# A change to a kernel

A Trainium2 kernel in raw Bass. Each change is traced through the code before it is run; then its result is given, and at the end why.

## The inputs

From the reference program:

~~~python
D_MODEL = 1024
BATCH = 1
SEQ = 256
DEPTH = 2
N_MIXERS = 2
MLA_HEADS = 8
MLA_Q_RANK = 384
MLA_KV_RANK = 256
MLA_NOPE_DIM = 128
MLA_ROPE_DIM = 64
MLA_V_DIM = 128
ROPE_THETA = 10000.0
MOBA_HEADS = 8
MOBA_HEAD_DIM = D_MODEL // MOBA_HEADS
MOBA_BLOCK = 256
MOBA_TOP_K = 3
REL_BUCKETS = 32
REL_MAX_DISTANCE = 1024
D_FF = 4 * D_MODEL
Q_BLOCK = 128
RMS_EPS = 1e-6
N_MLA_LAYERS = (DEPTH + 1) // 2
N_MOBA_LAYERS = DEPTH // 2
DEPTH_2 = 1
GRID_W = 64
CTX_LEN = 256
EPS = 1e-6
NA_HEADS = 8
HEAD_DIM = 64
NA_WIDTH = NA_HEADS * HEAD_DIM
NA_ROWS = 8
NA_COLS = 16
SSD_HEADS = 8
SSD_HEAD_DIM = 64
SSD_WIDTH = SSD_HEADS * SSD_HEAD_DIM
SSD_GROUPS = 2
SSD_STATE = 128
SSD_CONV = 3
SSD_CHUNK = 128
GN = SSD_GROUPS * SSD_STATE
XBC_WIDTH = SSD_WIDTH + 2 * GN
MIX_WIDTH = NA_WIDTH + SSD_WIDTH
IN_WIDTH = 3 * NA_WIDTH + SSD_WIDTH + XBC_WIDTH + 2 * SSD_HEADS
D_FF_2 = 2816
FFN_CONV = 3
_drawn_inputs = setup_inputs
def setup_inputs(seed=0):
    out = dict(first_inputs(seed))
    for name, value in second_inputs(seed + 1).items():
        if name != "x":
            out[name + "_2"] = value
    return out
def setup_inputs(seed=0):
    import zlib
    import numpy as np
    out = dict(_drawn_inputs(seed))
    spreads = {}
    factors = {'mla_q_a_norm': 5.154,
     'mla_kv_a_norm': 3.461,
     'mla_q_nope_norm': 5.835,
     'mla_q_rope_norm': 8.0,
     'mla_k_nope_norm': 7.248,
     'mla_k_rope_norm': 8.0,
     'moba_q_norm': 8.0,
     'moba_k_norm': 8.0,
     'ctx_2': 5.284,
     'ada_b_2': 4.563,
     'norm1_w_2': 3.671,
     'rpb_2': 8.0,
     'ssd_conv_b_2': 57.518,
     'a_log_2': 3.469,
     'ssd_d_2': 64.0,
     'ssd_norm_w_2': 5.502,
     'norm2_w_2': 3.37,
     'ffn_conv_b_2': 35.345}
    for name, (base, spread) in spreads.items():
        noise = np.random.default_rng([zlib.crc32(name.encode()), seed]).standard_normal(out[name].shape)
        drawn = base * np.exp(spread * noise) if base else spread * noise
        out[name] = __import__('jax').numpy.asarray(drawn.astype(out[name].dtype))
    for name, factor in factors.items():
        out[name] = (out[name] * factor).astype(out[name].dtype)
    return out
~~~

## The kernel

This version passes the check below. Parts that the changes do not touch are left out, as marked.

~~~python
import math
from contextlib import ExitStack
import numpy as np
import concourse.bass as bass
from concourse import mybir
F32 = mybir.dt.float32
F32R = mybir.dt.float32r
I32 = mybir.dt.int32
ALU = mybir.AluOpType
ACT = mybir.ActivationFunctionType
AX = mybir.AxisListType
P = 128
T = 256
D = 1024
KD = D // P
EPS = 1e-6
H = 8
QR, KVR, NOPE, ROPE, VD = 384, 256, 128, 64, 128
FF = 4096
BUCKETS = 32
# ... lines 21 to 24 left out
NEG = -1e30
SLOT = 2048
# ... lines 27 to 35 stand in the diff
        out[name] = at
        at += n
    out[None] = at
    return out
CA, RA, KA = starts(COLS), starts(ROWS), starts(CONSTS)
# ... lines 41 to 44 left out
def alternate(steps):
    seq = [(0, 0), (0, 1), (1, 0)]
    for s in range(1, steps):
# ... lines 48 to 54 stand in the diff
def plan():
    small, at = {}, 0
    for name, n in SMALL:
        small[name] = at
# ... lines 59 to 89 left out
MLPS = {"mlp0": "d0", "mlp1": "d1"}
GC, GU, RELEASED, SU = plan()
# ... lines 92 to 104 left out
def window_order():
# ... lines 106 to 114 left out
    for kind, i in seq:
        if kind != "O":
            units[(kind, i)] = n
            n += 1
    return seq, units
def spread(ap, at, n):
# ... lines 121 to 128 stand in the diff
        def sem(name):
            return stack.enter_context(nc.semaphore(name))
        raw = sbuf("raw", [P, 2, SLOT])
        split = sbuf("split", [P, 2, 2, SLOT], F32R)
        acts = sbuf("acts", [P, 2, 2, 2048], F32R)
        x = sbuf("x", [P, 2, D])
        work = sbuf("work", [P, 6144])
        bias = sbuf("bias", [P, 4096])
        gates = sbuf("gates", [P, 2, D])
        arena = sbuf("arena", [P, 14336])
        cols = sbuf("cols", [P, CA[None]])
        rows = sbuf("rows", [P, RA[None]])
        consts = sbuf("consts", [P, KA[None]])
# ... lines 142 to 148 stand in the diff
        sc = sbuf("sc", [P, 2, 8])
        ps = [stack.enter_context(nc.psum_tensor(f"bank{i}", [P, 512], F32)) for i in range(8)]
        def col(name, a=0, n=None):
            n = COLS[name] - a if n is None else n
            return cols[:, CA[name] + a:CA[name] + a + n]
        def row(name, a=0, n=None):
            n = ROWS[name] - a if n is None else n
            return rows[:, RA[name] + a:RA[name] + a + n]
        def const(name, a=0, n=None):
            n = CONSTS[name] - a if n is None else n
            return consts[:, KA[name] + a:KA[name] + a + n]
# ... lines 160 to 169 left out
        ident = const("ident")
        q0 = view(arena, 0, 2, H * 192)
        kv = view(arena, 3072, 2, H * 256)
        qnT = view(arena, 7168, H, T)
        knT = view(arena, 9216, H, T)
        qpT = view(arena, 11264, 4, T)
# ... lines 176 to 182 stand in the diff
        relu_t = view(arena, 0, 2, 512)
        square_t = view(arena, 1024, 2, 512)
        ctx = view(work, 0, 2, D)
        nqk = view(arena, 0, 2, 2 * NA)
# ... lines 187 to 201 left out
        select = arena[0:16, 0:2048]
# ... lines 203 to 206 left out
        gact = view(arena, 1024, 2, T)
        prod_t = view(arena, 2048, 2, T)
# ... lines 209 to 220 stand in the diff
        def act_pair(which, k, a, n):
            return tuple(acts[:, which, p, k * T + a:k * T + a + n] for p in range(2))
        x_in_sb = sem("x_loaded")
        ctx_in_sb = sem("ctx_loaded")
        params_in, consts_in_sb = sem("params_loaded"), sem("consts_loaded")
        select_in_sb = sem("select_loaded")
        rpb_loaded = sem("rpb_loaded")
        w_loaded = [sem(f"w_loaded{i}") for i in range(2)]
        hi_ready, lo_ready = sem("w_hi_ready"), sem("w_lo_ready")
        gemm_ready, down_used = sem("gemm_ready"), sem("chunk_used")
        out_hi, hidden_hi, glu_taps = sem("head_out_hi_ready"), sem("hidden_hi_ready"), sem("glu_outer_taps")
        down_loaded = [sem(f"glu_down_loaded{i}") for i in range(2)]
# ... lines 233 to 239 stand in the diff
        dve_step, pool_step = sem("dve_step"), sem("pool_step")
        normed = sem("rows_normed")
        x_normed = [sem(f"x_normed{t}") for t in range(2)]
        x_added, x_sq = sem("gated_product_added"), sem("x_squares_summed")
        latents_normed, heads_normed = sem("latents_normed"), sem("heads_normed")
        sq_ready, sq_used = sem("squares_ready"), sem("squares_used")
        angles, rotations = sem("angles_ready"), sem("rotations_ready")
        max_ready, exp_done, probs_ready = sem("max_ready"), sem("exp_done"), sem("probs_ready")
        silu_c, squared = sem("silu_c"), sem("relu_squared")
        ada_in = [sem(f"ada_in{i}") for i in range(2)]
        ada_used, ctx_terms = sem("ada_used"), sem("ctx_terms")
        means_ready, roots_ready = sem("means_ready"), sem("roots_ready")
        conv_mid, conv_act = sem("conv_centre"), sem("conv_activated")
        sp_abs, sp_exp, sp_u, sp_ln = (sem("softplus_" + n) for n in ("abs", "exp", "one_plus", "ln"))
        a_exp, dA_ready, ecum_ready = sem("a_exp"), sem("dA_ready"), sem("exp_cum")
        xw_ready, seg_exp = sem("xw_ready"), sem("seg_exp")
        w_mat, y_used, nqk_ready = sem("mask_matrix_ready"), sem("mask_matrix_used"), sem("nqk_rotated")
        glu_mid, glu_act = sem("glu_centre"), sem("glu_activated")
        out_ready, stored = sem("out_ready"), sem("stored")
        def gbank(u):
            return ps[u % 4]
        def sbank(u):
            return ps[4 + u % 4]
        def gemm_out(eng, u, i=None):
            eng.wait_ge(gemm_ready, u + 1 if i is None else 4 * i + (u + 1))
        def gemm_gone(eng, u):
            eng.wait_ge(gemm_free[u % 4], u // 4 + 1)
        def small_out(eng, u):
            eng.wait_ge(small_ready, u + 1)
        def small_gone(eng, u):
            eng.wait_ge(small_free[u % 4], u // 4 + 1)
# ... lines 271 to 273 left out
            def step(self, ins):
                ins.then_inc(self.sem, 1)
                self.n += 1
            def settle(self):
                self.eng.wait_ge(self.sem, self.n + self.turn)
# ... lines 279 to 285 left out
        def released(eng, c, i=None, per=0):
            kind, value = RELEASED[c]
# ... lines 288 to 301 left out
        def _(sp):
            sp.dma_start(x[:, :, :], x_in).then_inc(x_in_sb, 16)
            def load(name, j, i=None, pitch=0):
                c = GC[name] + j
                w, at = weights[name], j
# ... lines 307 to 348 left out
            def load_down(step, i=None):
                if i is not None or step >= 2:
                    sp.wait_ge(down_lo, step - 1 if i is None else 4 * i + (step - 1))
# ... lines 352 to 374 left out
        def _(pool):
            pool.memset(half[:, :], -0.5).then_inc(pool_step, 1)
            pool.wait_ge(pool_step, 1)
            def roots(first, last):
                for n in range(first, last):
# ... lines 380 to 402 stand in the diff
            roots(7, 9)
            for n in range(8):
# ... lines 405 to 407 left out
                pool.dma_start(bias[:, 2048 * u:2048 * u + 2048], weights["ada"][n + 2]).then_inc(ada_in[u], 16)
                acc, t = part[:, 12 + n // 2, :], [ctx_term(n, kk) for kk in range(4)]
                sums = [(t[0], t[0], t[1]), (t[2], t[2], t[3])] + ([(t[0], t[0], t[2]), (acc, acc, t[0])] if n % 2
                                                                   else [(acc, t[0], t[2])])
                for m, (dst, a, b) in enumerate(sums):
                    if m > 1:
                        pool.wait_ge(pool_step, CTX0 + 7 * (n // 2) + 3 * (n % 2) + m)
                    pool.tensor_tensor(dst, a, b, ALU.add).then_inc(pool_step, 1)
# ... lines 416 to 422 left out
        def _(pe):
            def small_start(u):
                if u >= 4:
                    pe.wait_ge(small_free[u % 4], u // 4)
            def gemm_start(u, i=None):
                if u >= 4:
                    pe.wait_ge(gemm_free[u % 4], u // 4 if i is None else i + u // 4)
            def weights_in(c, i=None, pitch=0):
                pe.wait_ge(lo_ready, c + 1 if i is None else pitch * i + (c + 1))
# ... lines 432 to 452 left out
            def rows_units(c, u, kts, width, piece, lhs, group=1, i=None, pitch=0):
                pieces = range(0, width, piece)
                for g in range(group):
                    weights_in(c + g, i, pitch)
                    w = slot(c + g, kts, width)
                    for m, a in enumerate(pieces):
                        for t in range(len(lhs)):
                            n = u + len(lhs) * m + t
                            if g == 0:
                                gemm_start(n, i)
                            for k in range(kts):
                                ins = product(gbank(n)[:, 0:piece], lhs[t](kts * g + k),
                                              tuple(p[:, k, a:a + piece] for p in w),
                                              g == 0 and k == 0, g == group - 1 and k == kts - 1)
                            if g == group - 1:
                                ins.then_inc(gemm_ready, 1)
                    if g < group - 1:
                        ins.then_inc(down_used, 1)
            def rows_gemm(name, chunks, kts, width, piece, lhs, group=1):
                per = len(lhs) * (width // piece)
                for j in range(0, chunks, group):
                    rows_units(GC[name] + j, GU[name] + per * (j // group), kts, width, piece, lhs, group)
            def rows_of(which, kts=0):
                return [lambda k, t=t: act_pair(which, kts + k, t * P, P) for t in range(2)]
# ... lines 477 to 484 left out
            def mlp(name, steps, tiles, turns, after=None):
                c0, u0, d0 = GC[name], GU[name], SU[MLPS[name]]
                seq = alternate(steps)
                def up(n, s, i=None):
                    weights_in(c0 + n, i, 8)
                    cols_unit(c0 + n, u0 + s, (0, 1), (0, 0), i)
                def down(n, s, i=None):
                    weights_in(c0 + n, i, 8)
                    pe.wait_ge(act_lo, LO0[name] + s + 1 if i is None else 4 * i + (LO0[name] + s + 1))
                    w = slot(c0 + n, tiles, D)
                    for half_ in range(2):
                        for t in range(2):
                            for k in range(tiles):
                                kt = (s % 2) * 2 + k
                                ins = product(sbank(d0 + 2 * half_ + t)[:, :], act_pair(1, kt, t * P, P),
                                              tuple(p[:, k, 512 * half_:512 * half_ + 512] for p in w),
                                              i is None and s == 0 and k == 0,
                                              i is None and s == steps - 1 and k == tiles - 1)
                            if i is None and s == steps - 1:
                                ins.then_inc(small_ready, 1)
                    if i is not None or s < steps - 1:
                        ins.then_inc(down_used, 1)
                for n in range(3):
                    if n == 2:
                        for u in range(d0, d0 + 4):
                            small_start(u)
                    (down if seq[n][0] else up)(n, seq[n][1])
                with pe.Fori(0, turns) as i:
                    for n in range(3, 11):
                        (down if seq[n][0] else up)(n, seq[n][1], i)
                for n in range(3 + 8 * turns, len(seq)):
# ... lines 516 to 521 stand in the diff
                    if kind == "S":
                        small_start(u)
                        scores(u, h)
                    elif kind == "P":
# ... lines 526 to 528 left out
                    else:
                        small_gone(pe, SU[name] + unit_c[("P", h)])
                        small_start(u)
                        pt = att[:, 2048 + 1024 * (h % 2):2048 + 1024 * (h % 2) + 384]
# ... lines 533 to 542 stand in the diff
                                    for a, f in enumerate(fs) for t in range(2)])
            for n in range(3):
                small_gone(pe, SU["cT"] + n)
            rows_gemm("mla_uq", 4, 3, 384, 384, rows_of(1))
# ... lines 547 to 561 left out
            def scores0(u, h):
# ... lines 563 to 567 left out
                pe.matmul(b[:, T:384], qpT[a:a + 64, h // 2, 0:P], kpT[a:a + 64, 0:P], start=False, stop=True)\
                    .then_inc(small_ready, 1)
# ... lines 570 to 794 left out
            d0 = SU["d2"]
# ... lines 796 to 798 left out
            def down(s, i=None):
                pe.wait_ge(act_lo, LO0["glu"] + s + 1 if i is None else 4 * i + (LO0["glu"] + s + 1))
                pe.wait_ge(down_lo, s + 1 if i is None else 4 * i + (s + 1))
                at = 2 * (s % 2)
                for half_ in range(2):
                    for t in range(2):
# ... lines 805 to 807 left out
                        if i is None and s == KF2 - 1:
                            ins.then_inc(small_ready, 1)
# ... lines 810 to 816 left out
            with pe.Fori(0, 5) as i:
                for s in range(1, 5):
                    up(s + 1, i)
                    down(s, i)
# ... lines 821 to 829 stand in the diff
                    return act.activation(out_, in_, ACT.Copy)
                return act.activation(out_, in_, ACT.Copy, scale=scale)
            def split_hi(c, i=None, pitch=0):
                loads = 16 * (c // 2 + 1)
                act.wait_ge(w_loaded[c % 2], loads if i is None else 8 * pitch * i + loads)
                n = chunk_width(c)
                copy(split[:, c % 2, 0, 0:n], raw[:, c % 2, 0:n]).then_inc(hi_ready, 1)
# ... lines 837 to 841 left out
            def empty(u, dst, n=512, scale=None, a=0):
                gemm_out(act, u)
                src = gbank(u)[:, a:a + n]
                copy(dst, src, scale).then_inc(gemm_free[u % 4], 1)
            def small_empty(u, dst, n=512, scale=None):
                small_out(act, u)
                copy(dst, sbank(u)[:, 0:n], scale).then_inc(small_free[u % 4], 1)
# ... lines 849 to 852 left out
            def pair_empty(u, dst, scale=None):
                small_out(act, u)
                copy(dst, halves(u), scale).then_inc(small_free[u % 4], 1)
# ... lines 856 to 871 left out
            def norm_second_tile(root):
                act.wait_ge(roots_ready, root)
                copy(xn[:, 1, :], x[:, 1, :], stat[:, 1:2]).then_inc(x_normed[1], 1)
# ... lines 875 to 880 left out
            def mlp(name, steps, turns, hidden, beside=None, peel=0):
                c0, seq = GC[name], alternate(steps)
                def chunk(n, i=None):
                    used(c0 + n, i, 8)
                    if not seq[n][0]:
                        hidden(seq[n][1], i)
                    if beside:
                        beside(n, i)
                for n in range(3 + 8 * peel):
                    chunk(n)
                with act.Fori(peel, turns) as i:
                    for n in range(3, 11):
# ... lines 893 to 912 stand in the diff
                    k = 2 * n + f
                    ins = copy(acts[:, 1, 0, k * T:(k + 1) * T], sbank(SU["cT"] + n)[:, f * T:(f + 1) * T],
                               col("c_norm", k, 1))
                ins.then_inc(act_hi, 1)
            used(GC["mla_in"] + 3)
            n = 0
            for name, dst, each, per in (("mla_uq", q0, 192, 2), ("mla_ukv", kv, 256, 4)):
                for m in range(8):
                    u, t, p = GU[name] + m, m % 2, m // 2
                    if m % per == 0 and (name, m) != ("mla_ukv", 4):
# ... lines 923 to 928 left out
                    sq = att[:, 512 * (n % 2):512 * (n % 2) + 2 * w].rearrange("p (a b) -> p a b", a=2)
                    act.activation(sq, src, ACT.Square).then_inc(sq_ready, 1)
                    copy(dst[:, t, 2 * each * p:2 * each * (p + 1)], gbank(u)[:, 0:2 * each])\
                        .then_inc(gemm_free[u % 4], 1)
                    n += 1
            small_empty(SU["kpe"], kpT, T)
            for n in range(4):
                pair_empty(SU["qn"] + n, pair(qnT, n), col("q_nope"))
            for n in range(4):
                pair_empty(SU["kn"] + n, pair(knT, n), col("k_nope"))
            for n in range(2):
                pair_empty(SU["qp"] + n, pair(qpT, n))
            used(GC["mla_ukv"] + 1)
            def causal_attention(name, count):
                def probabilities(h):
                    b = h % 2
                    act.wait_ge(max_ready, count + h + 1)
                    for tile, a, n in ((1, 0, 256), (0, 256, 128)):
                        ins = act.activation(att[:, 1024 + 512 * b + a:1024 + 512 * b + a + n],
                                             att[:, 512 * b + a:512 * b + a + n], ACT.Exp,
                                             bias=stat[:, 56 + 2 * b + tile:57 + 2 * b + tile],
# ... lines 950 to 954 left out
                def head_out(h):
                    u = SU[name] + unit_c[("O", h)]
                    small_out(act, u)
                    copy(acts[:, 1, 0, h * T:(h + 1) * T], sbank(u)[:, 0:T]).then_inc(out_hi, 1)
                for h in range(H + 2):
                    if h < H:
                        probabilities(h)
                    if h >= 2:
# ... lines 963 to 983 stand in the diff
                    act.activation(relu_t[:, s % 2, :], gbank(u)[:, :], ACT.Relu).then_inc(gemm_free[u % 4], 1)
                    act.wait_ge(gemm_free[u % 4], u // 4 + 1 if i is None else i + (u // 4 + 1))
                    hi = acts[:, 1, 0, 512 * (s % 2):512 * (s % 2) + 512]
                    if name == "mlp0":
                        act.activation(hi, relu_t[:, s % 2, :], ACT.Square).then_inc(hidden_hi, 1)
                        return
                    act.activation(square_t[:, s % 2, :], relu_t[:, s % 2, :], ACT.Square).then_inc(squared, 1)
                    act.wait_ge(squared, s + 1 if i is None else 4 * i + (s + 1))
                    copy(hi, square_t[:, s % 2, :]).then_inc(hidden_hi, 1)
                mlp(name, 16, 3, hidden, beside, peel)
            project_to_x("mla_o")
# ... lines 995 to 1007 stand in the diff
                    used(c0 + j, i, 4)
# ... lines 1009 to 1058 left out
            for j in range(4):
# ... lines 1060 to 1062 left out
                for n in (2 * j, 2 * j + 1):
                    u, y, m = conv_units[n]
                    gemm_out(act, u)
                    act.activation(y, gbank(u)[:, 0:m], ACT.Identity, scale=col("conv_w", 3 * n + 1, 1),
                                   bias=col("conv_b", n, 1)).then_inc(conv_mid, 1)
# ... lines 1068 to 1103 left out
            for i in range(2 * H + 1):
                if i < 2 * H:
                    u = SU["na"] + unit_w[("S", i)]
                    act.wait_ge(max_ready, 2 * H + i + 1)
                    act.activation(att[:, 1024 + 512 * (i % 2):1536 + 512 * (i % 2)], sbank(u)[:, :], ACT.Exp,
                                   bias=stat[:, 56 + i % 2:57 + i % 2], accum_out=stat[:, 60 + i % 2:61 + i % 2])\
# ... lines 1110 to 1158 left out
        def _(v):
            st = Steps(v, dve_step)
            step, settle = st.step, st.settle
            roots = []
# ... lines 1163 to 1228 left out
            def scaled_lo(name, n, k0, tiles, gain, hi):
                u = SU[name] + n
                v.wait_ge(act_hi, hi)
                for a in range(tiles):
                    at = (k0 + a) * T
# ... lines 1234 to 1239 left out
            def add_units(units, ns, small=False, gate=None):
# ... lines 1241 to 1253 left out
                if gate is not None:
                    for n in ns:
                        half, t = n // 2, n % 2
                        dst = x[:, t, 512 * half:512 * (half + 1)]
                        v.tensor_tensor(dst, dst, att[:, 512 * n:512 * (n + 1)], ALU.add).then_inc(x_added, 1)
# ... lines 1259 to 1265 left out
            def mlp(name, steps, turns, per, hidden, beside=None, peel=0, after=None):
                c0, seq = GC[name], alternate(steps)
                def chunk(n, i=None):
                    used(c0 + n, i, 8)
                    if not seq[n][0]:
                        hidden(seq[n][1], i)
                    if beside:
                        beside(n, i)
                for n in range(3 + 8 * peel):
                    chunk(n)
                with v.Fori(peel, turns) as i:
                    st.enter(i, per, peel)
                    for n in range(3, 11):
                        chunk(n, i)
                st.leave(turns - peel)
                for n in range(3 + 8 * turns, len(seq) - 1):
# ... lines 1282 to 1295 stand in the diff
                step(v.tensor_scalar(ang[:, 32 * t:32 * t + 32], const("inv_freq"), posf[:, t:t + 1], None, ALU.mult))
            settle()
            step(v.tensor_scalar(turns, ang, 1.0 / (2 * math.pi), MAGIC, ALU.mult, ALU.add))
# ... lines 1299 to 1308 left out
            step(v.tensor_scalar(sines, ang, pi32, -pi32, ALU.min, ALU.max))
            settle()
            step(v.scalar_tensor_tensor(cosines, sines, -1.0, sines, ALU.mult, ALU.min))
# ... lines 1312 to 1317 stand in the diff
            for s_, (a, n) in enumerate(widths):
                for t in range(2):
# ... lines 1320 to 1332 left out
                step(v.scalar_tensor_tensor(kp[t], kp[t], stat[:, 6 + t:7 + t], row("k_rope"), ALU.mult, ALU.mult))
# ... lines 1334 to 1349 left out
            for n in range(16):
# ... lines 1351 to 1365 left out
                at = (8 if n < 8 else 40) + 8 * t + 2 * p
# ... lines 1367 to 1376 left out
            qp = qh[:, :, NOPE:192]
            step(v.tensor_tensor(qp, qp, spread(stat[:, 24:40], 1, ROPE), ALU.mult))
            settle()
            step(v.tensor_tensor(qp, qp, spread(row("q_rope"), 0, 16), ALU.mult))
# ... lines 1381 to 1397 left out
            def causal_attention(name, scale, bias_of, count):
# ... lines 1399 to 1418 left out
                def head_lo(h):
                    u = SU[name] + unit_c[("O", h)]
                    v.wait_ge(out_hi, count + h + 1)
                    v.tensor_tensor(acts[:, 1, 1, h * T:(h + 1) * T], sbank(u)[:, 0:T],
                                    acts[:, 1, 0, h * T:(h + 1) * T].bitcast(F32), ALU.subtract)\
                        .then_inc(small_free[u % 4], 1)
# ... lines 1425 to 1436 left out
            def square_relu(name):
                def hidden(s, i=None):
                    u, b = GU[name] + s, s % 2
                    if name == "mlp0":
                        v.wait_ge(gemm_free[u % 4], u // 4 + 1 if i is None else i + (u // 4 + 1))
                        step(v.tensor_tensor(square_t[:, b, :], relu_t[:, b, :], relu_t[:, b, :], ALU.mult))
                        settle()
                    v.wait_ge(hidden_hi, HID0[name] + s + 1 if i is None else 4 * i + (HID0[name] + s + 1))
                    v.tensor_tensor(acts[:, 1, 1, 512 * b:512 * b + 512], square_t[:, b, :],
# ... lines 1446 to 1481 stand in the diff
                    for m in range(j - 1, j + 1) if j % 2 else ():
                        v.wait_ge(sq_ready, 4 * i + (17 + m))
                        sq = att[:, 512 * (m % 2):512 * (m % 2) + 512].rearrange("p (a b) -> p a b", a=4)
                        v.tensor_reduce(stat[:, bass.ds(8 * i + (8 + 16 * (m % 2) + 4 * (m // 2)), 4)], sq, AX.X,
                                        ALU.add).then_inc(sq_used, 1)
# ... lines 1487 to 1491 left out
            for t in range(2):
                used(GC["qkv"] + 9 + t)
                qk = qkv[:, t, 0:2 * D].rearrange("p (h d) -> p h d", d=P)
                ins = v.tensor_tensor(qk, qk, spread(stat[:, 8 + 16 * t:24 + 16 * t], 1, P), ALU.mult)
                if t:
                    ins.then_inc(heads_normed, 1)
# ... lines 1498 to 1504 stand in the diff
            cols_out("m1", col("mlp_norm", 8, 8))
            used(GC["moba_o"] + 3)
# ... lines 1507 to 1509 left out
            def ada_half(n, i=None):
# ... lines 1511 to 1513 left out
                chunk, half_ = (n - 3) // 2, (n - 3) % 2
                v.wait_ge(ada_in[half_], 64 * k + 16 * (chunk + 1))
# ... lines 1516 to 1613 left out
            grid = const("grid")
# ... lines 1615 to 1664 left out
            for g in range(2):
# ... lines 1666 to 1668 left out
                upto, since = const("upto", 0, P), const("since", P, P)
# ... lines 1670 to 1746 left out
                step(v.tensor_tensor(heads(yrow[:, t, :]), heads(xsr[:, t, :]), spread(row("ssd_d"), 1, 64), ALU.mult))
# ... lines 1748 to 1820 left out
def t5_thresholds():
    n = np.arange(1, 4096)
    exact = BUCKETS // 2
    large = exact + (np.log(n.astype(np.float32) / np.float32(exact)) / np.float32(math.log(1024 / exact))
                     * np.float32(BUCKETS - exact)).astype(np.int32)
    bucket = np.where(n < exact, n, np.minimum(large, BUCKETS - 1))
    return np.array([0] + [n[bucket >= b][0] for b in range(1, BUCKETS)], np.float32)
def constants():
    i = np.arange(P)
    upto = (i[:, None] <= i[None, :]).astype(np.float32)
    one = np.ones((P, P), np.float32)
    c = np.zeros((P, KA[None]), np.float32)
    def put(name, a):
        c[:, KA[name]:KA[name] + CONSTS[name]] = a
# ... lines 1835 to 1842 left out
    tok = np.arange(T)
    freqs = np.float32(10000.0) ** (-np.arange(16, dtype=np.float32) / np.float32(16))
    ang = np.concatenate([(tok // 64).astype(np.float32)[:, None] * freqs, (tok % 64).astype(np.float32)[:, None] * freqs], 1)
# ... lines 1846 to 1852 stand in the diff
def kernel(**inputs):
    import concourse.bacc as bacc
# ... lines 1855 to 1864 left out
    def mlp(layer):
        parts = (chunks(g["mlp_w_in"][layer], KD, 256), chunks(g["mlp_w_out"][layer], 2, D))
        return np.stack([parts[down][step] for down, step in alternate(FF // 256)])
    ada = g["ada_w_2"][0].reshape(2, 4, P, 12, 512).transpose(3, 0, 2, 1, 4).reshape(24, P, 2048)
    weights = {
# ... lines 1870 to 1881 left out
    col = {
# ... lines 1883 to 1890 left out
        "fconv_w": g["ffn_conv_w_2"][0].reshape(3, KF2, P).transpose(2, 1, 0).reshape(P, 3 * KF2),
        "fconv_b": tiles(g["ffn_conv_b_2"]), "ssd_norm": tiles(g["ssd_norm_w_2"]),
# ... lines 1893 to 1899 stand in the diff
    wide = np.full((H, 15, 64 + 127), NEG, np.float32)
    wide[:, :, 48:79] = rpb
    col_start = np.clip(np.arange(64) - 8, 0, 48)
# ... lines 1903 to 1905 left out
        per_w[w, :, :, a:a + 16] = wide[:, :, 63 - w + a:63 - w + a + 16]
    rpb_l = np.empty((2, 64, 2, H, 4, 64), np.float32)
# ... lines 1908 to 1920 stand in the diff
    nc = bacc.Bacc("TRN2", target_bir_lowering=False, num_devices=1)
    arrays = {}
    def dram(name, a):
        arrays[name] = a
# ... lines 1925 to 1934 stand in the diff
~~~

## The check

Each version is built for the chip and then run in the instruction-level simulator with its race detector on. The run must end, and the outputs must be finite and agree with the reference within bounds. A version can fail by a data race, a semaphore race, a deadlock, NaN or inf, wrong values, a read of memory that it has not written, or a refusal by the build. The simulator fills memory that was never written with NaN and refuses most reads of bytes that still belong to an earlier tile.

## Change 1, to the kernel above

~~~diff
--- before.py
+++ after.py
@@ -27,9 +27,10 @@
 MAGIC = 12582912.0
 COLS = dict(attn_norm=16, mlp_norm=16, c_norm=5, q_nope=1, k_nope=1, moba_q=1, moba_k=1, norm1=8, norm2=8,
             ada_cols=32, conv_w=24, conv_b=8, fconv_w=3 * KF2, fconv_b=KF2, ssd_norm=4, c=8, c_ctx=8)
-ROWS = dict(q_rope=ROPE, k_rope=ROPE, table=BUCKETS * H, dt_bias=16, a_log=16, ssd_d=8)
-CONSTS = dict(ident=128, upto=256, since=256, after=128, before=128, ones=128, causal=384, grid=128, inv_freq=32,
-              thresholds=32)
+ROWS = dict(q_rope=ROPE, k_rope=ROPE, dt_bias=16, a_log=16, ssd_d=8)
+CONSTS = dict(ident=128, upto=256, since=256, after=128, before=128, ones=128, causal=384, grid=128, inv_freq=32)
+T5ROWS = 8
+T5N = T5ROWS * 384
 def starts(sizes):
     at, out = 0, {}
     for name, n in sizes.items():
@@ -48,7 +49,7 @@
         seq += [(0, s + 1)] if s + 1 < steps else []
         seq.append((1, s))
     return seq
-SMALL = [("h0", 4), ("cT", 3), ("kpe", 1), ("qn", 4), ("kn", 4), ("qp", 2), ("att0", 24), ("m0", 4), ("d0", 4),
+SMALL = [("t5a", 6), ("h0", 4), ("t5b", 18), ("cT", 3), ("kpe", 1), ("qn", 4), ("kn", 4), ("qp", 2), ("att0", 24), ("m0", 4), ("d0", 4),
          ("h1", 4), ("q1", 4), ("k1", 4), ("att1", 24), ("m1", 4), ("d1", 4), ("hx", 4), ("dtrow", 1),
          ("cum", 1), ("cumcol", 1), ("later", 1), ("xsrow", 5), ("state", 2), ("cb", 2),
          ("nq", 2), ("nk", 2), ("na", 32), ("seg", 8), ("yoff", 4), ("yT", 2), ("m2", 4), ("d2", 4)]
@@ -121,8 +122,8 @@
     dims = [list(x) for x in ap.ap]
     dims.insert(1 + at, [0, n])
     return bass.AP(ap.tensor, ap.offset, dims)
-def program(nc, weights, x_in, ctx_in, cols_in, rows_in, consts_in, select_in, pos_col_in, pos_row_in, rpb_in, gates_dram,
-            final_dram, out):
+def program(nc, weights, x_in, ctx_in, cols_in, rows_in, consts_in, select_in, pos_col_in, t5_pos_in, t5_cols_in, rpb_in, gates_dram,
+            final_dram, t5_dram, out):
     with ExitStack() as stack:
         def sbuf(name, shape, dt=F32):
             return stack.enter_context(nc.sbuf_tensor(name, shape, dt))
@@ -142,7 +143,9 @@
         stat = sbuf("stat", [P, 384])
         half = sbuf("half", [P, 48])
         posc = sbuf("posc", [P, 2], I32)
-        posr = sbuf("posr", [P, T], I32)
+        post = sbuf("post", [P, 448], I32)
+        t5c = sbuf("t5c", [P, 66])
+        t5w = sbuf("t5w", [P, 2, 32], F32R)
         posf = sbuf("posf", [P, 2])
         rot = sbuf("rot", [P, 2, 2, 32])
         adac = sbuf("adac", [P, 80])
@@ -176,7 +179,7 @@
         kpT = view(arena, 12288, T)
         kpe2 = view(arena, 12544, 2, 128)
         proj = view(arena, 7168, 2, 704)
-        dist, deltas = bias[:, 3072:3456], bias[:, 3840:4096]
+        posb, t5d = bias[:, 3072:3520], bias[:, 3776:3808]
         qkv = view(arena, 0, 2, 3 * D)
         q1T = view(arena, 6144, H, T)
         k1T = view(arena, 8192, H, T)
@@ -209,12 +212,12 @@
         final = arena[:, 8192:8192 + D]
         raw_down = view(arena, 4096, 2, D)
         split_down = acts[:, 1, :, 1024:2048]
-        def above(b):
-            return bias[:, 3456:3840] if b % 2 else arena[:, 12032:12416]
-        def t5_term(b, h):
-            at = 8192 + 384 * (5 * (b % 2) + h - 3)
-            return arena[:, at:at + 384]
-        CTX0 = 5 * (BUCKETS - 1) + 1
+        def t5_ind(b):
+            return acts[:, 1, :, :].rearrange("p a b -> p (a b)")[:, 0:T5N]
+        def t5_rows(b):
+            at = 8576 if b % 2 else 0
+            return arena[0:32, at:at + T5N]
+        CTX0 = 1
         def ctx_term(n, kk):
             at = (12288 if n % 2 else 2048) + 512 * kk
             return arena[:, at:at + 512]
@@ -233,7 +236,8 @@
         down_hi, down_lo, glu_used = sem("glu_down_hi"), sem("glu_down_lo"), sem("glu_down_used")
         act_hi, act_lo = sem("activation_hi_ready"), sem("activation_lo_ready")
         final_in, gates_in = sem("final_loaded"), sem("gates_loaded")
-        t5_start, t5_above, t5_terms = sem("t5_started"), sem("t5_above"), sem("t5_terms")
+        t5_pos_sb, t5_inds, t5_evicted = sem("t5_params_loaded"), sem("t5_indicators"), sem("t5_evicted")
+        t5_stored, t5_bias_in = sem("t5_rows_stored"), sem("t5_bias_loaded")
         gemm_free = [sem(f"gemm_free{i}") for i in range(4)]
         small_ready = sem("small_ready")
         small_free = [sem(f"small_free{i}") for i in range(4)]
@@ -380,23 +384,7 @@
                     a, b = ROOTS[n]
                     pool.wait_ge(means_ready, n + 1)
                     pool.tensor_tensor(stat[:, a:b], stat[:, a:b], half[:, 0:b - a], ALU.pow).then_inc(roots_ready, 1)
-            roots(0, 5)
-            pool.wait_ge(t5_start, 1)
-            def add_terms(b, i=None):
-                pool.wait_ge(t5_terms, b if i is None else 2 * i + b)
-                for h in range(3, H):
-                    acc = bias[:, 384 * h:384 * (h + 1)]
-                    pool.tensor_tensor(acc, acc, t5_term(b, h), ALU.add).then_inc(pool_step, 1)
-            with pool.Fori(0, (BUCKETS - 4) // 2) as i:
-                add_terms(1, i)
-                pool.wait_ge(pool_step, 10 * i + 6)
-                add_terms(2, i)
-                pool.wait_ge(pool_step, 10 * i + 11)
-            roots(5, 6)
-            for b in range(BUCKETS - 3, BUCKETS):
-                add_terms(b)
-                pool.wait_ge(pool_step, 5 * b + 1)
-            roots(6, 7)
+            roots(0, 7)
             pool.wait_ge(small_ready, SU["att1"] + 24)
             for j in range(2):
                 pool.dma_start(bias[:, 2048 * j:2048 * j + 2048], weights["ada"][j]).then_inc(ada_in[j], 16)
@@ -516,6 +504,14 @@
                     (down if seq[n][0] else up)(n, seq[n][1])
                     if after:
                         after(n)
+            def t5_products(b):
+                pe.wait_ge(t5_inds, b + 1)
+                for n in range(6):
+                    u = SU["t5b"] + 6 * (b - 1) + n if b else SU["t5a"] + n
+                    ind = t5_ind(b)[:, 512 * n:512 * (n + 1)]
+                    small_start(u)
+                    pe.matmul(sbank(u)[0:32, :], t5w[:, 0, :], ind, start=True, stop=False)
+                    pe.matmul(sbank(u)[0:32, :], t5w[:, 1, :], ind, start=False, stop=True).then_inc(small_ready, 1)
             def causal_attention(name, scores, value, count):
                 for kind, h in seq_c:
                     u = SU[name] + unit_c[(kind, h)]
@@ -533,10 +529,14 @@
                         pe.matmul(sbank(u)[:, 0:T], value(0, h), pt[:, 0:T], start=True, stop=False)
                         pe.matmul(sbank(u)[:, P:T], value(1, h), pt[:, T:384], start=False, stop=True)\
                             .then_inc(small_ready, 1)
+            t5_products(0)
             pe.wait_ge(consts_in_sb, 16)
             rows_to_cols("h0")
             pe.wait_ge(act_lo, LO["h0"])
-            rows_gemm("mla_in", 4, 4, 352, 352, rows_of(0), 2)
+            for j in range(2):
+                rows_units(GC["mla_in"] + 2 * j, GU["mla_in"] + 2 * j, 4, 352, 352, rows_of(0), 2)
+                t5_products(1 + j)
+            t5_products(3)
             pe.wait_ge(latents_normed, 1)
             for n, fs in enumerate(((0, 1), (2, 3), (4,))):
                 flip(SU["cT"] + n, [(T * a + P * t, proj[:, t, f * P:(f + 1) * P])
@@ -821,9 +821,11 @@
             down(KF2 - 1)
         @block.scalar
         def _(act):
+            act.dma_start(post[:, :], t5_pos_in).then_inc(t5_pos_sb, 16)
+            act.dma_start(t5c[:, :], t5_cols_in).then_inc(t5_pos_sb, 16)
             act.dma_start(consts[:, :], consts_in).then_inc(consts_in_sb, 16)
             for dst, src in ((cols[:, :], cols_in), (rows[:, :], rows_in),
-                             (posc[:, :], pos_col_in), (posr[:, :], pos_row_in)):
+                             (posc[:, :], pos_col_in)):
                 act.dma_start(dst, src).then_inc(params_in, 16)
             def copy(out_, in_, scale=None):
                 if scale is None:
@@ -893,20 +895,40 @@
                         chunk(n, i)
                 for n in range(3 + 8 * turns, len(seq) - 1):
                     chunk(n)
+            def t5_evict(b):
+                for n in range(6):
+                    u = SU["t5b"] + 6 * (b - 1) + n if b else SU["t5a"] + n
+                    small_out(act, u)
+                    if b >= 2 and n == 0:
+                        act.wait_ge(t5_stored, 16 * (b - 1))
+                    act.activation(t5_rows(b)[:, 512 * n:512 * (n + 1)], sbank(u)[0:32, :], ACT.Identity,
+                                   bias=t5c[0:32, 65:66]).then_inc(small_free[u % 4], 1)
+            def t5_store(b):
+                for n in range(6):
+                    small_gone(act, SU["t5b"] + 6 * (b - 1) + n if b else SU["t5a"] + n)
+                act.dma_start(t5_dram[:, T5N * b:T5N * (b + 1)], t5_rows(b)).then_inc(t5_stored, 16)
+            act.wait_ge(t5_pos_sb, 32)
+            t5_evict(0)
             split_hi(0)
             split_hi(1)
+            t5_store(0)
             cols_hi("h0")
-            act.wait_ge(params_in, 64)
+            act.wait_ge(params_in, 48)
             act.activation(sc[:, :, :], col("c", 0, 16).rearrange("p (a b) -> p a b", a=2), ACT.Silu)\
                 .then_inc(silu_c, 1)
             act.wait_ge(angles, 1)
-            act.activation(rot[:, :, :, :].rearrange("p a b c -> p (a b c)"), bias[:, 128:256], ACT.Sin)\
+            act.activation(rot[:, :, :, :].rearrange("p a b c -> p (a b c)"), bias[:, 3648:3776], ACT.Sin)\
                 .then_inc(rotations, 1)
             for n in range(4):
                 if n < 3:
                     used(GC["mla_in"] + n)
                 for t in range(2 * (n % 2)):
                     empty(GU["mla_in"] + n - 1 + t, proj[:, t, 352 * (n // 2):352 * (n // 2) + 352], 352)
+                if n % 2:
+                    t5_evict(1 + n // 2)
+                    t5_store(1 + n // 2)
+            t5_evict(3)
+            t5_store(3)
             for n, fs in enumerate((2, 2, 1)):
                 small_out(act, SU["cT"] + n)
                 for f in range(fs):
@@ -963,21 +985,15 @@
                         head_out(h - 2)
                     if 1 <= h <= H:
                         transposed(h - 1)
+            act.wait_ge(t5_stored, 64)
+            for g in range(4):
+                act.dma_start(bias[32 * g:32 * g + 32, 0:3072].rearrange("p (h c) -> p h c", h=H),
+                              t5_dram[8 * g:8 * g + 8, :].rearrange("h (r c) -> r h c", c=384))\
+                    .then_inc(t5_bias_in, 16)
             causal_attention("att0", 0)
             def all_used(name, n):
                 for j in range(n):
                     used(GC[name] + j)
-            def t5_terms_of(n, i=None):
-                b = n - 1
-                if b < 1:
-                    return
-                k = 0 if i is None else i
-                act.wait_ge(t5_above, 8 * k + b)
-                if b >= 2:
-                    act.wait_ge(pool_step, 40 * k + (5 * (b - 2) + 1))
-                for h in range(3, H):
-                    ins = copy(t5_term(b, h), above(b), deltas[:, bass.ds(8 * H * k + (H * b + h), 1)])
-                ins.then_inc(t5_terms, 1)
             def square_relu(name, beside=None, peel=0):
                 def hidden(s, i=None):
                     u = GU[name] + s
@@ -995,13 +1011,11 @@
             norm_second_tile(5)
             cols_hi("m0")
             used(GC["mla_o"] + 3)
-            square_relu("mlp0", t5_terms_of)
+            square_relu("mlp0")
             x_squares(SU["d0"], range(4), True)
             norm_second_tile(6)
             cols_hi("h1")
             used(GC["mlp0"] + 31)
-            t5_terms_of(BUCKETS - 1)
-            t5_terms_of(BUCKETS)
             c0, u0 = GC["qkv"], GU["qkv"]
             with act.Fori(0, 2) as i:
                 for j in range(4):
@@ -1282,14 +1296,36 @@
                     chunk(n)
                     if after:
                         after(n)
+            def t5_indicator(b):
+                if b:
+                    v.wait_ge(small_ready, SU["t5b"] + 6 * (b - 1) if b > 1 else SU["t5a"] + 6)
+                ind = t5_ind(b).rearrange("p (r c) -> p r c", c=384)
+                for half_, a, n in ((1, 0, 256), (0, 256, 128)):
+                    q = posb[:, 384 + 32 * half_ + T5ROWS * b:384 + 32 * half_ + T5ROWS * (b + 1)]
+                    ins = v.scalar_tensor_tensor(ind[:, :, a:a + n], spread(q, 1, n), t5c[:, 64:65],
+                                                 spread(posb[:, a:a + n], 0, T5ROWS), ALU.subtract, ALU.is_ge)
+                    if half_:
+                        step(ins)
+                    else:
+                        ins.then_inc(t5_inds, 1)
+            v.wait_ge(t5_pos_sb, 32)
+            step(v.tensor_copy(posb, post[:, :]))
+            step(v.tensor_tensor(t5d, t5c[:, 0:32], t5c[:, 32:64], ALU.subtract))
+            settle()
+            step(v.tensor_copy(t5w[:, 0, :], t5d))
+            settle()
+            step(v.tensor_tensor(t5w[:, 1, :], t5d, t5w[:, 0, :].bitcast(F32), ALU.subtract))
+            settle()
+            t5_indicator(0)
             v.wait_ge(x_in_sb, 16)
             norm_rows(x, xn, xn)
-            v.wait_ge(params_in, 64)
+            v.wait_ge(params_in, 48)
             v.wait_ge(consts_in_sb, 16)
             split_lo(0)
             cols_out("h0", col("attn_norm", 0, 8))
             split_lo(1)
-            ang, turns, cosines, sines = (bias[:, a:a + 64] for a in (0, 64, 128, 192))
+            t5_indicator(1)
+            ang, turns, cosines, sines = (bias[:, a:a + 64] for a in (3520, 3584, 3648, 3712))
             step(v.tensor_copy(posf[:, :], posc[:, :]))
             settle()
             for t in range(2):
@@ -1312,6 +1348,8 @@
             settle()
             v.tensor_scalar(cosines, cosines, math.pi / 2, None, ALU.add).then_inc(angles, 1)
             all_used("mla_in", 3)
+            t5_indicator(2)
+            t5_indicator(3)
             for u in range(4):
                 gemm_gone(v, GU["mla_in"] + u)
             widths = ((0, QR), (QR, KVR), (QR + KVR, ROPE))
@@ -1446,36 +1484,11 @@
                                     acts[:, 1, 0, 512 * b:512 * b + 512].bitcast(F32), ALU.subtract)\
                         .then_inc(act_lo, 1)
                 return hidden
-            table = row("table")
-            step(v.tensor_scalar(dist[:, 0:256], posr[:, :], -1.0, posf[:, 1:2], ALU.mult, ALU.add))
-            step(v.tensor_scalar(dist[:, 256:384], posr[:, 0:P], -1.0, posf[:, 0:1], ALU.mult, ALU.add))
-            step(v.tensor_tensor(deltas[:, H:], table[:, H:], table[:, 0:-H], ALU.subtract))
-            for h in range(H):
-                ins = v.tensor_scalar(bias[:, 384 * h:384 * h + 384], const("causal"), table[:, h:h + 1], None, ALU.add)
-                if h < H - 1:
-                    step(ins)
-            ins.then_inc(t5_start, 1)
-            v.wait_ge(t5_start, 1)
-            def bucket_step(b, i=None):
-                if b == 0:
-                    return
-                k = 0 if i is None else i
-                settle()
-                if b > 2:
-                    v.wait_ge(t5_terms, 8 * k + (b - 2))
-                v.tensor_scalar(above(b), dist, const("thresholds")[:, bass.ds(8 * k + b, 1)], None, ALU.is_ge)\
-                    .then_inc(t5_above, 1)
-                v.wait_ge(t5_above, 8 * k + b)
-                for h in range(3):
-                    acc = bias[:, 384 * h:384 * h + 384]
-                    step(v.scalar_tensor_tensor(acc, above(b), deltas[:, bass.ds(8 * H * k + (H * b + h), 1)], acc,
-                                                ALU.mult, ALU.add))
-            mlp("mlp0", 16, 3, 28, square_relu("mlp0"), bucket_step)
+            mlp("mlp0", 16, 3, 4, square_relu("mlp0"))
             add_units(SU["d0"], range(4), small=True)
             norm_x(2)
             cols_out("h1", col("attn_norm", 8, 8))
             used(GC["mlp0"] + 31)
-            bucket_step(BUCKETS - 1)
             with v.Fori(0, 2) as i:
                 for j in range(4):
                     used(GC["qkv"] + j, i, 4)
@@ -1498,7 +1511,7 @@
                 else:
                     step(ins)
             used(GC["qkv"] + 11)
-            v.wait_ge(pool_step, 5 * (BUCKETS - 1) + 1)
+            v.wait_ge(t5_bias_in, 64)
             causal_attention("att1", 1.0 / math.sqrt(P), lambda h: bias[:, 384 * h:384 * h + 384], H)
             project_to_x("moba_o")
             norm_x(3)
@@ -1846,7 +1859,6 @@
     grid = np.stack([np.cos(ang), np.sin(ang)], 1)
     put("grid", grid.reshape(2, P, 64).transpose(1, 0, 2).reshape(P, 128))
     put("inv_freq", np.float32(10000.0) ** (-np.arange(0, 64, 2, dtype=np.float32) / np.float32(64)))
-    put("thresholds", t5_thresholds())
     select = np.zeros((16, 16, P), np.float32)
     select[np.arange(16), np.arange(16)] = 1.0
     return c, select.reshape(16, 16 * P)
@@ -1893,7 +1905,7 @@
         "c": tiles(g["c_2"]), "c_ctx": tiles(g["c_ctx_2"]),
     }
     row = {
-        "q_rope": g["mla_q_rope_norm"], "k_rope": g["mla_k_rope_norm"], "table": g["rel_bias_table"],
+        "q_rope": g["mla_q_rope_norm"], "k_rope": g["mla_k_rope_norm"],
         "dt_bias": g["dt_bias_2"], "a_log": g["a_log_2"], "ssd_d": g["ssd_d_2"],
     }
     rpb = g["rpb_2"][0]
@@ -1908,13 +1920,29 @@
     for r in range(4):
         rpb_l[r % 2, :, r // 2] = per_w[:, :, 7 - r:11 - r, :]
     consts, select = constants()
+    table, pos = g["rel_bias_table"], g["positions"].reshape(T)
+    t5_cols = np.zeros((4, BUCKETS, 66), np.float32)
+    t5_pos = np.empty((4, BUCKETS, 448), np.int32)
+    t5_pos[:, :, :384] = np.concatenate([pos, pos[:P]])
+    t5_pos[:, BUCKETS - 1, :384] = -np.concatenate([np.arange(T), np.arange(P)])
+    t5_cols[:, :, 64] = np.append(t5_thresholds()[1:], 1.0)
+    for q in range(4):
+        t5_cols[q, :BUCKETS - 1, 8 * q:8 * q + 8] = table[1:]
+        t5_cols[q, :BUCKETS - 1, 32 + 8 * q:40 + 8 * q] = table[:-1]
+        t5_cols[q, BUCKETS - 1, 8 * q:8 * q + 8] = NEG
+        for m in range(2):
+            at = P * m + 32 * q
+            t5_pos[q, :, 384 + 32 * m:416 + 32 * m] = pos[at:at + 32]
+            t5_pos[q, BUCKETS - 1, 384 + 32 * m:416 + 32 * m] = -np.arange(at, at + 32)
+    t5_cols[0, :, 65] = np.tile(table[0], 4)
     rows_tiled = lambda a: np.ascontiguousarray(a.reshape(2, P, D).transpose(1, 0, 2))
     data = {
         "x": rows_tiled(g["x"][0]), "ctx": rows_tiled(g["ctx_2"][0]),
         "cols": np.ascontiguousarray(np.concatenate([col[k] for k in COLS], 1)),
         "rows": np.concatenate([row[k].reshape(-1) for k in ROWS])[None],
         "consts": consts, "select": select,
-        "pos_col": np.ascontiguousarray(g["positions"].reshape(2, P).T), "pos_row": g["positions"].reshape(1, T),
+        "pos_col": np.ascontiguousarray(g["positions"].reshape(2, P).T), "t5_pos": t5_pos.reshape(P, 448),
+        "t5_cols": t5_cols.reshape(P, 66),
         "rpb": np.ascontiguousarray(rpb_l.reshape(P, 4096)),
         "gates": np.ascontiguousarray(ada_b[[2, 5]].reshape(1, 2 * D)), "final": g["final_norm_w_2"].reshape(1, D),
     }
@@ -1925,10 +1953,11 @@
         return nc.dram_tensor(name, a.shape, mybir.dt.from_np(a.dtype), kind="ExternalInput").ap()
     w_aps = {k: dram("w_" + k, a) for k, a in weights.items()}
     d = {k: dram("in_" + k, a) for k, a in data.items()}
-    for k in ("rows", "pos_row", "gates", "final"):
+    for k in ("rows", "gates", "final"):
         d[k] = bass.AP(d[k].tensor, 0, [[0, P], [1, data[k].shape[1]]])
     out = nc.dram_tensor("out", (P, 2, D), F32, kind="ExternalOutput").ap()
-    program(nc, w_aps, d["x"], d["ctx"], d["cols"], d["rows"], d["consts"], d["select"], d["pos_col"], d["pos_row"],
-            d["rpb"], d["gates"], d["final"], out)
+    t5_dram = nc.dram_tensor("t5_rows", (32, 4 * T5N), F32, kind="Internal").ap()
+    program(nc, w_aps, d["x"], d["ctx"], d["cols"], d["rows"], d["consts"], d["select"], d["pos_col"],
+            d["t5_pos"], d["t5_cols"], d["rpb"], d["gates"], d["final"], t5_dram, out)
     got = run(nc, [arrays], core_ids=[0]).results[0]["out"]
     return np.ascontiguousarray(got.reshape(P, 2, D).transpose(1, 0, 2).reshape(1, T, D))
~~~

### Trace

1. Diff, hunk by hunk.
- Constants: `table` and `thresholds` go; `T5ROWS = 8`, `T5N = 3072` arrive.
- `SMALL`: `t5a` (6) goes before `h0`, `t5b` (18) after it.
- `program` arguments: `t5_pos_in`, `t5_cols_in`, `t5_dram`.
- Buffers: `posr` out; `post`, `t5c`, `t5w` in; `posb` and `t5d` sit in `bias`.
- `t5_ind` in `acts[:, 1]`, `t5_rows` in `arena`, `CTX0 = 1`.
- Semaphores: `t5_pos_sb`, `t5_inds`, `t5_evicted`, `t5_stored`, `t5_bias_in`.
- Pool: the term loop goes, leaving `roots(0, 7)`.
- PE: `t5_products`, placed around `h0` and `mla_in`.
- ACT: two loads, `t5_evict`, `t5_store`, the reload into `bias`, and removal of `t5_terms_of`.
- DVE: `t5_indicator`, moved angles, `per` 28 to 4, and the `t5_bias_in` wait.
- Host: `t5_pos`, `t5_cols`, an internal DRAM tensor.

2. Unit numbering. `t5a` is 0..5, `h0` 6..9, `t5b` 10..27, `cT` 28..30. PE issues products(0), `h0`, products(1) after the first `mla_in` group, products(2) and products(3) after the second, then `cT`. That matches the order of `SMALL`, so the absolute `small_ready` counts hold. Unit 10 needs `small_free[2]` at 2: units 2 (ACT) and 6 (the h0 consumer). Unit 14 needs 3, which includes unit 10 from `t5_evict(1)`. Each unit is freed once.

3. Can the indicator buffer be overwritten while PE reads it? `t5_indicator(1)` waits for `small_ready` 6, `t5_indicator(2)` for 10 + 6 = 16, `t5_indicator(3)` for 22. Each value is the end of the previous six products. PE waits `t5_inds >= b + 1`, which sits on the second DVE write only; the first write increments `dve_step`. The Trainium skill describes VectorE as strict FIFO with a pipeline drain between ops, so the later completion covers the earlier write. `cT` copies into `acts[:, 1, 0]` follow `small_out` of unit 28 or later, after all products.

4. Operands. `ind` is `[P, 8, n]`. `spread(q, 1, n)` gives `[P, 8, n]` with a zero inner step, and `spread(posb..., 0, 8)` gives the same shape. A row block has 8 * 384 = 3072 columns, or six matmuls of 512, each one bank. The stationary operand is `[128, 32]` and the output has 32 partitions. `t5w` is written with `settle()` between hi and lo, and before the first indicator.

5. Values. `(q - threshold) >= k` is distance at or above the threshold. Partition `BUCKETS - 1` of each block computes `-i - 1 >= -j`, true for j > i, with weight `NEG`. Output row 8g + h takes only block g; the base `table[0]` comes from `t5c[0:32, 65:66]`, tiled over four groups. Reload puts row r of group g at partition 32g + r, columns 384h + c, as `bias_of` reads it. The values agree.

6. Deadlock? ACT's `t5_evict(0)` needs only the early DVE and PE work. PE's second group needs products(1), which needs `t5_indicator(1)` (issued before `all_used("mla_in", 3)`) and ACT's evict(1), reached after chunk 1. products(2) needs `t5_indicator(2)`, reached after chunk 2. No cycle is visible.

7. Removed waits. Pool's `pool_step` now starts at 1 after the memset, which matches `CTX0 = 1`. DVE's mlp0 had 28 steps per turn: 8 buckets of 3, plus 4 hidden squares; 4 is right without buckets. `params_in` has three loads, so 48 fits. `bias` columns 3072..3808 hold positions, angles and deltas, outside 0..3072 that the reload writes. att1's reads wait for `t5_bias_in` 64, the total of four loads.

8. Arena slots. Even `b` uses `arena[0:32, 0:3072]`, odd `b` 8576..11648; `proj` ends at 7168 + 1408 = 8576, so no overlap there. The slot of `t5_evict(2)` is the one store 0 reads. Is that store finished? The guard is `act.wait_ge(t5_stored, 16 * (b - 1))`, 16 for b = 2. Issued by then on ACT: `t5_store(0)` before `cols_hi("h0")`, and `t5_store(1)` at n = 1. `t5_store(1)` waits only for `small_gone`, not for store 0. Both add 16 to the same `t5_stored`.

9. Can store 1 supply that 16? The Trainium skill, in its DMA page, says completion is not FIFO per issuing engine, that each participating engine's completion counts separately, and that two DMAs in flight on one semaphore can satisfy an intermediate wait early; it asks for one semaphore per in-flight slot. So increments of store 0 or 1, or a mixture, can meet `>= 16`. At b = 3 the value is 32 while stores 0, 1 and 2 have been issued (`t5_store(2)` precedes `t5_evict(3)`), so a mixture of their increments may make 32, with store 1 still reading 8576..11648. By contrast `w_loaded`, `ada_in` and `down_loaded` have one semaphore per slot. This is a semaphore race, in the printed lines.

10. What guards store 2 after that? `q0 = view(arena, 0, 2, H * 192)` covers 0..3072, and ACT copies into it after `t5_store(3)`. The only later wait on `t5_stored` is 64, placed just before `causal_attention("att0", 0)`, after the `q0` copies and after `pair_empty` into `qnT` and `knT` (7168..11264, crossing store 3's slot). Lines 923 to 928 are left out but unchanged, so they cannot name the new `t5_stored`. Nothing orders store 2's read of partitions 0..31 with the `q0` write: a data race too, later in the run than step 9.

11. DRAM side: the reload waits for 64, the total of four stores, so it is ordered after all of them.

12. Weighing. Values, unit counts and progress hold. Two faults remain: the ambiguous intermediate waits on `t5_stored` at evict(2) and evict(3), and the unguarded reuse of `t5_rows` by `q0`, `qnT` and `knT`. The ambiguous wait is met first on the ACT queue and does not depend on timing to be ambiguous. The forecast is a semaphore race, with a data race as the next most likely report.

Verdict before the run: it fails with a semaphore race (chance of passing: 10 in 100).

### Result

The version failed with a semaphore race.

~~~text
SemaphoreRace: Activation (I-4949) waits for semaphore $127 t5_rows_stored >= 16, which can be met by Activation (I-4898) (incremented it to 16) and also by Activation (I-4939) (incremented it to 32): on hardware the wait may pass after either.
~~~

## Trying a fix

Steps 8 and 9 found it: I-4949 is the wait for 16 in `t5_evict(2)`, while I-4898 and I-4939 are `t5_store(0)` and `t5_store(1)`. Each arena slot needs its own semaphore. Step 10's reuse by `q0`, `qnT` and `knT` needs the final wait before `cT`.

~~~diff
--- before.py
+++ after.py
@@ -238,5 +238,5 @@
         final_in, gates_in = sem("final_loaded"), sem("gates_loaded")
         t5_pos_sb, t5_inds, t5_evicted = sem("t5_params_loaded"), sem("t5_indicators"), sem("t5_evicted")
-        t5_stored, t5_bias_in = sem("t5_rows_stored"), sem("t5_bias_loaded")
+        t5_stored, t5_bias_in = [sem(f"t5_rows_stored{i}") for i in range(2)], sem("t5_bias_loaded")
         gemm_free = [sem(f"gemm_free{i}") for i in range(4)]
         small_ready = sem("small_ready")
@@ -901,5 +901,5 @@
                     small_out(act, u)
                     if b >= 2 and n == 0:
-                        act.wait_ge(t5_stored, 16 * (b - 1))
+                        act.wait_ge(t5_stored[b % 2], 16 * (b // 2))
                     act.activation(t5_rows(b)[:, 512 * n:512 * (n + 1)], sbank(u)[0:32, :], ACT.Identity,
                                    bias=t5c[0:32, 65:66]).then_inc(small_free[u % 4], 1)
@@ -907,5 +907,5 @@
                 for n in range(6):
                     small_gone(act, SU["t5b"] + 6 * (b - 1) + n if b else SU["t5a"] + n)
-                act.dma_start(t5_dram[:, T5N * b:T5N * (b + 1)], t5_rows(b)).then_inc(t5_stored, 16)
+                act.dma_start(t5_dram[:, T5N * b:T5N * (b + 1)], t5_rows(b)).then_inc(t5_stored[b % 2], 16)
             act.wait_ge(t5_pos_sb, 32)
             t5_evict(0)
@@ -930,4 +930,6 @@
             t5_evict(3)
             t5_store(3)
+            for i in range(2):
+                act.wait_ge(t5_stored[i], 32)
             for n, fs in enumerate((2, 2, 1)):
                 small_out(act, SU["cT"] + n)
@@ -986,5 +988,4 @@
                     if 1 <= h <= H:
                         transposed(h - 1)
-            act.wait_ge(t5_stored, 64)
             for g in range(4):
                 act.dma_start(bias[32 * g:32 * g + 32, 0:3072].rearrange("p (h c) -> p h c", h=H),
~~~

At `t5_evict(2)` and `t5_evict(3)` only one store has been issued on the slot's semaphore, so 16 names that store; the next follows the wait on ACT. Waiting for 32 on both orders all stores before the `q0`, `qnT` and `knT` copies and before the reload. The stores need nothing after that point, so no deadlock arises. One semaphore is added. The left-out arena views and the precision of the `t5w` products remain risks. Chance of passing: 77 in 100.

The patched version passed the check.

The pass confirms that one semaphore per slot removes the ambiguous waits; the patched version was not run on a chip. It is a cure. The waits for 32 were not tested alone. "needs the final wait before `cT`" asks too much: slot 0 is needed free before the `q0` copies, slot 1 only before `qnT`. So store 3's overlap with the `cT`, `q0` and `kv` copies is given up.

## Why change 1 failed

A wait for a DMA completion count is safe from an uncounted increment only if that is ordered after the wait or after the increments counted; store 1's is neither. The chip's reason is the one in step 9: completion is not FIFO per issuing engine. Store 0 may still be reading, so a chip could store wrong rows; not run there. Before the change, the `above` and `t5_term` buffers were guarded by `t5_terms` and `pool_step`, counts of compute instructions, and no DMA read them.

The trace in hindsight. The forecast was right, and steps 8 and 9 decided it. Step 3's "a pipeline drain between ops, so the later completion covers the earlier write" holds by the strict FIFO that the step names, not by the drain, which the Trainium skill's VectorE page calls a start-to-start gap, not a data-visibility fence; the patched version keeps those lines and passes. Step 4 miscounts: its "six matmuls of 512" are six units of two matmuls each, one with `t5w[:, 0, :]` and one with `t5w[:, 1, :]`; the unit counts are unaffected. Recounted and sound: `small_ready` 6, 16, 22; `mlp0` 28 = 24 + 4; `proj` ending at 8576.

The second fault, step 10's store 2 and store 3 against `q0`, `qnT` and `knT`, was reported by no run. Step 10 leaves out `qpT`, which starts at 11264 and also crosses store 3's slot, 8576 to 11648. The patched version orders all of these copies after the stores with its two waits for 32.

To carry over. When a slot is guarded by a wait for a DMA completion count, list every increment of that semaphore that the wait does not count. One that is ordered neither after the wait nor after the counted increments can help to meet the count, and the wait then does not prove that the slot is free.
